# A change to a kernel

A Trainium2 kernel in raw Bass. Each change is traced through the code before it is run; then its result is given, and at the end why.

## The inputs

From the reference program:

~~~python
D_MODEL = 1024
BATCH = 1
SEQ = 256
DEPTH = 2
N_EVEN = (DEPTH + 1) // 2
N_ODD = DEPTH // 2
MEM_LEN = 256
NORM_EPS = 1e-6
MLA_HEADS = 8
MLA_NOPE = 64
MLA_ROPE = 32
MLA_QK = MLA_NOPE + MLA_ROPE
MLA_V = 64
MLA_Q_RANK = 384
MLA_KV_RANK = 256
ROPE_BASE = 10000.0
Q_BLOCK = 128
RW_HEADS = 8
RW_HEAD = 64
RW_DIM = RW_HEADS * RW_HEAD
RW_DECAY_LORA = 64
RW_AAA_LORA = 64
RW_GATE_LORA = 128
RW_LN_EPS = 64e-5
MLA_IN = MLA_Q_RANK + MLA_KV_RANK + MLA_ROPE
RW_IN = 3 * RW_DIM + RW_DECAY_LORA + RW_AAA_LORA + RW_GATE_LORA
EVEN_IN = MLA_IN + RW_IN
EVEN_MIX = MLA_HEADS * MLA_V + RW_DIM
SSM_INNER = 2 * D_MODEL
SSM_HEAD = 64
SSM_HEADS = SSM_INNER // SSM_HEAD
SSM_GROUPS = 4
SSM_STATE = 128
SSM_CONV = 4
SSM_CHUNK = 256
SSM_CONV_DIM = SSM_INNER + 2 * SSM_GROUPS * SSM_STATE
ODD_IN = SSM_INNER + SSM_CONV_DIM + SSM_HEADS
X_HEADS = 4
X_HEAD = 128
X_DIM = X_HEADS * X_HEAD
FFN_HIDDEN = -((-8 * D_MODEL) // (3 * 256)) * 256
EPS = 1e-6
CONV_WIDTH = 4
LRU_BLOCKS = 8
def setup_inputs(seed=0):
    out = dict(first_inputs(seed))
    for name, value in second_inputs(seed + 1).items():
        if name != "x":
            out[name + "_2"] = value
    return out
def setup_inputs(seed=0):
    import zlib
    import numpy as np
    out = dict(_drawn_inputs(seed))
    spreads = {}
    factors = {'mla_q_norm': 3.19,
     'mla_q_hnorm': 3.383,
     'mla_k_hnorm': 4.449,
     'xa_norm_x': 3.919,
     'xa_norm_mem': 2.769,
     'xa_q_hnorm': 3.499,
     'xa_k_hnorm': 3.944,
     'ln_mix_2': 2.69,
     'ln_ffn_2': 2.677,
     'e_lru_b_a_2': 8.0,
     'e_lru_b_i_2': 4.09,
     'e_q_norm_2': 8.0,
     'e_k_norm_2': 8.0,
     'e_sinks_2': 24.368,
     'o_out_norm_2': 21.594}
    for name, (base, spread) in spreads.items():
        noise = np.random.default_rng([zlib.crc32(name.encode()), seed]).standard_normal(out[name].shape)
        drawn = base * np.exp(spread * noise) if base else spread * noise
        out[name] = jnp.asarray(drawn.astype(out[name].dtype))
    for name, factor in factors.items():
        out[name] = (out[name] * factor).astype(out[name].dtype)
    return out
~~~

## The kernel

This version passes the check below. Parts that the changes do not touch are left out, as marked.

~~~python
from contextlib import ExitStack
import numpy as np
import concourse.bass as bass
from concourse import mybir
F32 = mybir.dt.float32
F32R = mybir.dt.float32r
I32 = mybir.dt.int32
U32 = mybir.dt.uint32
ALU = mybir.AluOpType
ACT = mybir.ActivationFunctionType
AX = mybir.AxisListType.X
P = 128
# ... lines 13 to 19 left out
BANKS = 8
BANK = 512
# ... lines 22 to 28 left out
def shape_constants():
# ... lines 30 to 41 left out
    row, col = p % 64, f[:, 0:64]
# ... lines 43 to 57 left out
    at, where = 0, {}
# ... lines 59 to 76 left out
    at, where = 0, {}
# ... lines 78 to 100 left out
        self.new_semaphore, self.engine, self.sem, self.count = new_semaphore, engine, None, 0
    def enter(self, stage):
        self.sem, self.count = self.new_semaphore(f"{stage}_{self.engine}_done"), 0
    def tick(self):
        self.count += 1
        return self.sem, 1
    def at(self):
        return self.sem, self.count
class Bank:
    def __init__(self, ap):
        self.ap, self.free = ap, None
class Slot:
    def __init__(self, ap, low, sem):
        self.ap, self.low, self.sem, self.loads, self.free, self.lent = ap, low, sem, 0, None, False
def build(nc, a, out, stages=None):
    with ExitStack() as ctx:
        def new_semaphore(name):
            return ctx.enter_context(nc.semaphore(name))
        def sb(name, cols, dt=F32):
            return ctx.enter_context(nc.sbuf_tensor(name, [P, cols], dt))
# ... lines 121 to 143 left out
        psum = ctx.enter_context(nc.psum_tensor("banks", [P, BANKS * BANK], F32))
# ... lines 145 to 155 left out
        def const(name):
            at, n = CONST_AT[name]
            return consts[:, at:at + n]
        ident = const("ident")
        banks = [Bank(psum[:, b * BANK:(b + 1) * BANK]) for b in range(BANKS)]
        turn = [0]
        def take_bank():
            turn[0] += 1
            return banks[(turn[0] - 1) % BANKS]
# ... lines 165 to 191 left out
        V, S, M, G = (Lane(new_semaphore, n) for n in ("vector", "scalar", "tensor", "gpsimd"))
        block = ctx.enter_context(nc.Block())
# ... lines 194 to 206 left out
            def _(dve):
                for due in unseen(dve, before):
                    dve.wait_ge(*due)
            @block.scalar
            def _(act):
                for due in unseen(act, before):
                    act.wait_ge(*due)
            @block.tensor
            def _(pe):
                for due in unseen(pe, before if tensor_too else None):
                    pe.wait_ge(*due)
            @block.gpsimd
            def _(pool):
                for due in unseen(pool, before):
                    pool.wait_ge(*due)
# ... lines 222 to 229 left out
                    def _(sp):
                        sp.dma_start(dst, src, allow_slow_non_contiguous=True).then_inc(self.sem, 16)
                    return dst
                @block.gpsimd
                def _(pool):
                    pool.dma_start(dst, src, allow_slow_non_contiguous=True).then_inc(self.sem, 16)
# ... lines 236 to 245 left out
        def pass_over_first_slot(loads):
            turn, used = slot_turn[0], 0
# ... lines 248 to 261 left out
            def _(sp):
                for due in unseen(sp, slot.free):
                    sp.wait_ge(*due)
                sp.dma_start(view, src.rearrange("(k p) n -> p k n", p=shape3[0])).then_inc(slot.sem, 16)
# ... lines 266 to 300 left out
        def transpose_split(src, n_k, ready, high, low, gain, gain_ready, between=None):
            for k0 in range(0, n_k, 2):
# ... lines 303 to 318 left out
                def _(act):
# ... lines 320 to 322 left out
                    for k in ks:
                        if gain is None:
                            act.copy(high[:, k, :], part(k)).then_inc(*S.tick())
# ... lines 326 to 342 left out
        def reciprocal_root(x, n, ready):
            @block.gpsimd
            def _(pool):
                for due in unseen(pool, ready):
                    pool.wait_ge(*due)
                pool.tensor_tensor(x, x, const("minus_half")[:, 0:n], ALU.pow).then_inc(*G.tick())
# ... lines 349 to 363 left out
            def _(dve):
                dve.wait_ge(*summed)
                dve.tensor_scalar(rstd, rstd, 1.0 / n, eps, ALU.mult, ALU.add).then_inc(*V.tick())
# ... lines 367 to 440 left out
        def split_piece(view, low_view, shape, landed, after=None):
# ... lines 442 to 446 left out
            def _(act):
                for due in unseen(act, landed, piece_free[at], after):
                    act.wait_ge(*due)
                act.copy(high, view).then_inc(*S.tick())
# ... lines 451 to 454 left out
                    def _(dve):
                        dve.wait_ge(*rounded)
                        dve.tensor_tensor(low_view, view, high.bitcast(F32), ALU.subtract).then_inc(*V.tick())
                    return V.at()
                @block.gpsimd
                def _(pool):
                    pool.wait_ge(*rounded)
                    pool.tensor_tensor(low_view, view, high.bitcast(F32), ALU.subtract).then_inc(*G.tick())
# ... lines 463 to 469 left out
        def project_parts(lhs, n_k, w, n_cols, ready, take, first_col=0, after=None, during={}):
# ... lines 471 to 491 left out
            for i, (c0, n, k0, k1) in enumerate(pieces):
                run_ahead(i, len(pieces), split_one, split, parts_ready)
                if k0 == 0:
                    two = [take_bank() for _ in range(TT)]
# ... lines 496 to 517 left out
        def project_few(parts, n, ready, dst, turned_sb=None):
# ... lines 519 to 531 left out
            def _(act):
                act.wait_ge(*have)
                act.copy(turned_sb[0:n, :], bank.ap[0:n, 0:T]).then_inc(*S.tick())
# ... lines 535 to 546 left out
            def _(dve):
                dve.wait_ge(*have)
                dve.tensor_copy(dst, bank2.ap[:, 0:TT * n].rearrange("p (t n) -> p t n", t=TT)).then_inc(*V.tick())
# ... lines 550 to 552 left out
        def copy_out(dst):
            def take(ps, mark, t, c0, n):
                flip[0] += 1
                if flip[0] % 2:
                    @block.scalar
                    def _(act):
                        act.wait_ge(*mark)
                        act.copy(dst[:, t, c0:c0 + n], ps).then_inc(*S.tick())
                    return S.at()
                @block.vector
                def _(dve):
                    dve.wait_ge(*mark)
                    dve.tensor_copy(dst[:, t, c0:c0 + n], ps).then_inc(*V.tick())
# ... lines 566 to 569 left out
            def _(dve):
                dve.wait_ge(*mark)
                dve.tensor_tensor(h[:, t, c0:c0 + n], h[:, t, c0:c0 + n], ps, ALU.add).then_inc(*V.tick())
# ... lines 573 to 591 left out
        def head_norm(x, n_heads, width, ready, gain, scratch):
            r, have = per_head_rstd(x, n_heads, width, ready, True, EPS, scratch)
            @block.vector
            def _(dve):
                dve.wait_ge(*have)
                dve.tensor_tensor(x, x, r.unsqueeze(2).to_broadcast([P, n_heads, width]), ALU.mult).then_inc(*V.tick())
                dve.wait_ge(*V.at())
                dve.tensor_tensor(x, x, gain.unsqueeze(1).to_broadcast([P, n_heads, width]), ALU.mult).then_inc(*V.tick())
# ... lines 600 to 615 left out
        def attention(q, k, v, heads, d, dv, scale, y, ready, mask=None, causal=False, sink=None):
# ... lines 617 to 620 left out
            def turn_qk(i):
# ... lines 622 to 634 left out
                def _(act):
                    for due in unseen(act, turned, qk_used.get(i - 2)):
                        act.wait_ge(*due)
                    act.copy(qk[0:d, :], bank.ap[0:d, :]).then_inc(*S.tick())
# ... lines 639 to 682 left out
            def turn_weights(i):
# ... lines 684 to 695 left out
                def _(pe):
                    for due in unseen(pe, bank.free, weights[i]):
                        pe.wait_ge(*due)
                    for kt in range(TT):
                        for t in range(TT):
                            at = kt * T + t * P
                            last = pe.transpose(bank.ap[:, at:at + P], b["p"][:, t * T + kt * P:t * T + (kt + 1) * P],
                                                ident)
# ... lines 704 to 707 left out
                def _(act):
                    for due in unseen(act, turned, pt_used.get(i - 2)):
                        act.wait_ge(*due)
                    act.copy(b["pt"], bank.ap).then_inc(*S.tick())
                bank.free = S.at()
                turned_p[i] = S.at()
            def values(i):
# ... lines 715 to 730 left out
                def _(dve):
# ... lines 732 to 734 left out
                    dve.tensor_tensor(y(i), bank.ap[:, 0:TT * dv].rearrange("p (t n) -> p t n", t=TT),
                                      sm["sum"].unsqueeze(2).to_broadcast([P, TT, dv]), ALU.mult).then_inc(*V.tick())
# ... lines 737 to 743 left out
        def paired_attention(qkv, H, KVH, N, scale, y, ready, mask, sink, during):
# ... lines 745 to 754 left out
            def _(pool):
                for due in unseen(pool, ready):
                    pool.wait_ge(*due)
                for t in range(TT):
                    pool.tensor_copy(twice[:, t].rearrange("p j (s n) -> p j s n", s=2),
                                     qkv[:, t, H * N:HK * N].rearrange("p (j n) -> p j n", n=N).unsqueeze(2).to_broadcast([P, KVH, 2, N])
                                     ).then_inc(*G.tick())
            doubled = G.at()
            def turn_keys():
                bank = take_bank()
                @block.tensor
                def _(pe):
                    for due in unseen(pe, bank.free, doubled):
                        pe.wait_ge(*due)
                    for j in range(KVH):
                        for t in range(TT):
                            last = pe.transpose(bank.ap[:, j * T + t * P:j * T + (t + 1) * P], twice[:, t, j, :], ident)
# ... lines 772 to 774 left out
                def _(act):
                    act.wait_ge(*turned)
                    act.copy(kT, bank.ap[:, 0:KVH * T].rearrange("p (j t) -> p j t", t=T)).then_inc(*S.tick())
                bank.free = S.at()
            def turn_queries(p):
                bank = take_bank()
                @block.tensor
                def _(pe):
                    for due in unseen(pe, bank.free, ready):
                        pe.wait_ge(*due)
                    for t in range(TT):
                        last = pe.transpose(bank.ap[:, t * P:(t + 1) * P], qkv[:, t, p * P:(p + 1) * P], ident)
# ... lines 787 to 789 left out
                def _(act):
# ... lines 791 to 793 left out
                    act.copy(qT[p % 2], bank.ap[:, 0:T]).then_inc(*S.tick())
                bank.free = S.at()
                copied[p] = S.at()
            def scores(p):
                two = [take_bank() for g in range(2)]
                @block.tensor
                def _(pe):
                    for due in unseen(pe, two[0].free, two[1].free, copied[p]):
                        pe.wait_ge(*due)
                    for t in range(TT):
                        for g in range(2):
                            last = pe.matmul(two[g].ap[:, t * T:(t + 1) * T], qT[p % 2][half[g], t * P:(t + 1) * P],
# ... lines 806 to 809 left out
                for g in range(2):
                    weigh(2 * p + g, two[g], have)
# ... lines 812 to 837 left out
            def turn_weights(i):
# ... lines 839 to 849 left out
                def _(pe):
                    for due in unseen(pe, bank.free, weights[i]):
                        pe.wait_ge(*due)
                    for kt in range(TT):
                        for t in range(kt, TT):
                            at = kt * T + t * P
                            last = pe.transpose(bank.ap[:, at:at + P], b["p"][:, t * T + kt * P:t * T + (kt + 1) * P],
                                                ident)
# ... lines 858 to 860 left out
                def _(act):
# ... lines 862 to 864 left out
                    act.copy(b["pt"][:, 0:T], bank.ap[:, 0:T]).then_inc(*S.tick())
                    act.copy(b["pt"][:, T + P:2 * T], bank.ap[:, T + P:2 * T]).then_inc(*S.tick())
                bank.free = S.at()
                turned_p[i] = S.at()
            def values(i):
# ... lines 870 to 883 left out
                def _(dve):
# ... lines 885 to 887 left out
                    dve.tensor_tensor(y(i), bank.ap[:, 0:TT * N].rearrange("p (t n) -> p t n", t=TT),
                                      sm["sum"].unsqueeze(2).to_broadcast([P, TT, N]), ALU.mult).then_inc(*V.tick())
# ... lines 890 to 898 left out
                    if 0 <= n - back < pairs:
                        for g in range(2):
                            step(2 * (n - back) + g)
                if n < len(during):
                    during[n]()
            return V.at()
        def invert(groups, during={}, clear=False):
            r4 = lambda ap: ap.rearrange("p (g n) -> p g n", g=4)
            wide = lambda ap: ap.unsqueeze(1).to_broadcast([P, 4, 64])
            sides = (slice(0, 64), slice(64, 128))
            col = lambda j: slice(j * 64, (j + 1) * 64)
            for g in groups:
                g["blocks"], g["blocks_t"], g["low"] = (g[name][:, 0:256] for name in ("X", "NL", "Y"))
                @block.vector
                def _(dve):
                    for due in unseen(dve, g["ready"]):
                        dve.wait_ge(*due)
                    for b in sides:
                        dve.tensor_tensor(r4(g["blocks_t"])[b], g["NT"][b, :, b],
                                          const("pair64")[b].unsqueeze(1).to_broadcast([64, 4, 64]), ALU.mult).then_inc(*V.tick())
                    dve.wait_ge(*V.at())
                    dve.tensor_tensor(r4(g["blocks_t"]), r4(g["blocks_t"]), wide(const("ident64")), ALU.add).then_inc(*V.tick())
                g["turned"] = V.at()
            if clear:
                for g in groups:
                    @block.vector
                    def _(dve):
                        dve.memset(r4(g["XT"])[64:128, :, 0:64], 0.0).then_inc(*V.tick())
                    g["cleared"] = V.at()
            for g in groups:
                bank = take_bank()
                @block.tensor
                def _(pe):
                    for due in unseen(pe, bank.free, g["turned"]):
                        pe.wait_ge(*due)
                    for j in range(4):
                        for b in sides:
                            last = pe.matmul(bank.ap[b, col(j)], g["blocks_t"][b, col(j)], ident[b, b], start=True, stop=True)
                    last.then_inc(*M.tick())
                turned = M.at()
                @block.scalar
                def _(act):
                    for due in unseen(act, g["ready"]):
                        act.wait_ge(*due)
# ... lines 943 to 999 stand in the diff
            for g in groups:
                bank = take_bank()
                @block.tensor
                def _(pe):
                    for due in unseen(pe, bank.free, g["have"]):
                        pe.wait_ge(*due)
                    for j in range(4):
                        for b in sides:
                            last = pe.matmul(bank.ap[b, col(j)], g["blocks"][b, col(j)], ident[b, b], start=True, stop=True)
                    last.then_inc(*M.tick())
                turned = M.at()
                @block.scalar
                def _(act):
                    for due in unseen(act, g.get("cleared")):
                        act.wait_ge(*due)
                    act.wait_ge(*turned)
                    for b in (lower, upper):
                        act.copy(r4(g["XT"])[b, :, b], r4(bank.ap[b, 0:256])).then_inc(*S.tick())
                bank.free = g["turned"] = S.at()
                bank = take_bank()
                @block.tensor
                def _(pe):
                    for due in unseen(pe, bank.free):
                        pe.wait_ge(*due)
                    for j in range(4):
                        last = pe.matmul(bank.ap[lower, col(j)], g["NT"][upper, j, lower], g["blocks"][upper, col(j)], start=True, stop=True)
                    last.then_inc(*M.tick())
                have = M.at()
                @block.vector
                def _(dve):
                    dve.wait_ge(*have)
                    dve.tensor_copy(g["low"][lower, :], bank.ap[lower, 0:256]).then_inc(*V.tick())
                bank.free = g["low_have"] = V.at()
            for g in groups:
                bank = take_bank()
                @block.tensor
                def _(pe):
                    for due in unseen(pe, bank.free, g["low_have"], g["turned"]):
                        pe.wait_ge(*due)
                    for j in range(4):
                        last = pe.matmul(bank.ap[upper, col(j)], g["low"][lower, col(j)], r4(g["XT"])[lower, j, lower], start=True, stop=True)
                    last.then_inc(*M.tick())
                have = M.at()
                @block.vector
                def _(dve):
                    dve.wait_ge(*have)
                    dve.tensor_copy(r4(g["XT"])[upper, :, lower], r4(bank.ap[upper, 0:256])).then_inc(*V.tick())
                bank.free = V.at()
                g["have"] = [V.at(), g["turned"], g.get("cleared")]
        def mla_and_rwkv():
# ... lines 1050 to 1076 left out
            def _(dve):
                dve.wait_ge(rest_sem, 16)
            @block.scalar
            def _(act):
                act.wait_ge(rest_sem, 16)
            @block.tensor
            def _(pe):
                pe.wait_ge(rest_sem, 16)
            @block.gpsimd
            def _(pool):
                pool.wait_ge(rest_sem, 16)
# ... lines 1088 to 1100 left out
            def _(dve):
# ... lines 1102 to 1107 left out
                for t in range(TT):
                    dve.tensor_scalar(ang[:, t, :], const("inv_freq"), posf[:, t:t + 1], None, ALU.mult).then_inc(*V.tick())
# ... lines 1110 to 1128 left out
            def _(act):
                act.wait_ge(*reduced)
                for x in tables:
                    act.activation(x, x, ACT.Sin).then_inc(*S.tick())
# ... lines 1133 to 1158 left out
            def _(pool):
                for due in unseen(pool, kv_have):
                    pool.wait_ge(*due)
                for t in range(TT):
                    pool.tensor_copy(kh[t][:, :, 0:NO], kvh[t][:, :, 0:NO]).then_inc(*G.tick())
                    pool.tensor_copy(kh[t][:, :, NO:HD], proj[:, t, QR + KVR:MI].unsqueeze(1).to_broadcast([P, H, RO])
# ... lines 1165 to 1168 left out
            for xh in (qh, kh):
                for t in range(TT):
                    cos, sin = (x[:, t, :].unsqueeze(1).to_broadcast([P, H, 16]) for x in tables)
# ... lines 1172 to 1174 left out
            attention(lambda t, i: qh[t][:, i, :], lambda t, i: kh[t][:, i, :], lambda t, i: kvh[t][:, i, NO:128],
                      H, HD, 64, HD ** -0.5, lambda i: y[:, :, i * 64:(i + 1) * 64], rotated,
                      mask=const("causal"), causal=True)
# ... lines 1178 to 1194 left out
            def _(sp):
                for due in unseen(sp, have):
                    sp.wait_ge(*due)
# ... lines 1198 to 1208 left out
        def rwkv_shift(p, have):
# ... lines 1210 to 1212 left out
            wide = p.shape[2]
            prev = slot.ap[:, 0:TT * wide].rearrange("p (t n) -> p t n", t=TT)
# ... lines 1215 to 1217 left out
            def _(dve):
                for due in unseen(dve, slot.free):
                    dve.wait_ge(*due)
                dve.memset(prev[0:1, 0, :], 0.0).then_inc(*V.tick())
# ... lines 1222 to 1230 left out
            def write(par, mu):
                @block.vector
                def _(dve):
# ... lines 1234 to 1239 left out
                    dve.tensor_tensor(prev, prev, mu.unsqueeze(1).to_broadcast([P, TT, wide]), ALU.mult).then_inc(*V.tick())
# ... lines 1241 to 1244 left out
        def rwkv(p, y, keep, loaded, memory_half):
# ... lines 1246 to 1304 left out
            def _(dve):
                for t in range(TT):
                    dve.wait_ge(M.at()[0], products - TT + 1 + t)
                    dve.tensor_copy(gate[:, t, :], lora_banks[2 * TT + t].ap).then_inc(*V.tick())
# ... lines 1309 to 1313 left out
            def _(act):
                act.wait_ge(*have)
                act.activation(decay, decay, ACT.Sigmoid).then_inc(*S.tick())
                act.activation(lr, lr, ACT.Sigmoid).then_inc(*S.tick())
# ... lines 1318 to 1324 left out
            def _(dve):
                dve.wait_ge(*sig)
                dve.tensor_scalar(decay, decay, -float(np.exp(-0.5)), None, ALU.mult).then_inc(*V.tick())
# ... lines 1328 to 1350 left out
            def _(pool):
                pool.wait_ge(*keys_have)
                pool.tensor_tensor(rk, r, k, ALU.mult).then_inc(*G.tick())
            unscaled_read = G.at()
            @block.gpsimd
            def _(pool):
                pool.wait_ge(*unscaled_read)
                pool.tensor_tensor(rk, rk, both_tiles(r_k), ALU.mult).then_inc(*G.tick())
            rk_have = G.at()
            @block.vector
            def _(dve):
                dve.wait_ge(*root)
                dve.tensor_tensor(by_head(kk), by_head(kk), norm.unsqueeze(2).to_broadcast([P, TT * H, N]),
                                  ALU.mult).then_inc(*V.tick())
            have_kk = V.at()
            up, down = room3(TT, RW), room3(TT, RW)
            for t in range(TT):
                bank = take_bank()
                @block.tensor
                def _(pe):
                    for due in unseen(pe, bank.free, log_decay):
                        pe.wait_ge(*due)
                    pe.matmul(bank.ap, const("upto_mid"), decay[:, t, :], start=True, stop=True).then_inc(*M.tick())
# ... lines 1374 to 1388 left out
            def _(act):
                act.wait_ge(*excl)
                act.activation(scratch, scratch, ACT.Exp).then_inc(*S.tick())
# ... lines 1392 to 1405 left out
            def _(act):
                act.wait_ge(*have)
                act.activation(carry, bank.ap[:, 0:H // 2], ACT.Exp).then_inc(*S.tick())
# ... lines 1409 to 1426 left out
            def _(dve):
                for due in unseen(dve, scaled, carried):
                    dve.wait_ge(*due)
                dve.tensor_copy(small2, carry).then_inc(*V.tick())
# ... lines 1431 to 1445 left out
            for t in range(TT):
                groups = [dict(work[g], mv=work[g]["TTm"].rearrange("p (h n) -> p h n", h=4)) for g in range(2)]
                copied = []
                def turn_pair(i):
# ... lines 1450 to 1460 left out
                    def _(act):
                        for due in unseen(act, turned, idle[0], idle[1], scaled):
                            act.wait_ge(*due)
                        act.copy(tv[:, i, :], bank.ap).then_inc(*S.tick())
                    bank.free = S.at()
                    copied.append(S.at())
                def pair_scores(i):
                    one = [tv[half[g], i, :] for g in range(2)]
                    two = [take_bank() for g in range(2)]
# ... lines 1470 to 1479 left out
                    for g in range(2):
                        @block.vector
                        def _(dve):
                            for due in unseen(dve, have, idle[g]):
                                dve.wait_ge(*due)
                            dve.tensor_tensor(groups[g]["mv"][:, i, :], two[g].ap, const("quad"), ALU.mult).then_inc(*V.tick())
# ... lines 1486 to 1494 left out
                for g, w in enumerate(groups):
# ... lines 1496 to 1510 left out
                    def _(act):
                        act.wait_ge(*have)
                        act.copy(w["rhs"], bank.ap[:, 0:256]).then_inc(*S.tick())
# ... lines 1514 to 1521 left out
                for g, w in enumerate(groups):
# ... lines 1523 to 1535 left out
                    def _(act):
                        act.wait_ge(*have)
                        act.copy(w["sa"], bank.ap[:, 0:256]).then_inc(*S.tick())
                    bank.free = w["sa_have"] = S.at()
                for g, w in enumerate(groups):
# ... lines 1541 to 1564 left out
                    def _(act):
                        act.wait_ge(*have)
                        act.copy(by_side[:, t, g], bank.ap[:, 0:256].rearrange("p (j n) -> p j n", n=N)).then_inc(*S.tick())
# ... lines 1568 to 1589 left out
            wide = lambda x: x.unsqueeze(2).to_broadcast([P, H, N])
            @block.vector
            def _(dve):
# ... lines 1593 to 1599 left out
                for t in range(TT):
                    dve.tensor_tensor(yh[t], yh[t], wide(sv[:, t, :]), ALU.subtract).then_inc(*V.tick())
# ... lines 1602 to 1610 left out
            def _(dve):
                dve.wait_ge(*root)
                for t in range(TT):
                    dve.tensor_tensor(yh[t], yh[t], wide(sv[:, t, :]), ALU.mult).then_inc(*V.tick())
                    dve.tensor_tensor(sh[t], vh[t], wide(bv[:, t, :]), ALU.mult).then_inc(*V.tick())
# ... lines 1616 to 1733 left out
            def _(act):
                act.wait_ge(*have)
                act.activation(e, e, ACT.Exp, scale=-1.0).then_inc(*S.tick())
# ... lines 1737 to 1739 left out
            def _(dve):
                dve.wait_ge(*have)
                dve.tensor_scalar(w, e, 1.0, None, ALU.add).then_inc(*V.tick())
# ... lines 1743 to 1745 left out
            def _(act):
                act.wait_ge(*have)
                act.activation(lw, w, ACT.Ln).then_inc(*S.tick())
# ... lines 1749 to 1774 left out
        def mamba():
            INNER, NH, HDM, GR, NS = 2048, 32, 64, 4, 128
# ... lines 1777 to 1806 left out
            wide = lambda r: r.unsqueeze(1).to_broadcast([P, TT, NH])
# ... lines 1808 to 1874 left out
                def _(act):
                    act.wait_ge(*have)
                    act.activation(dst, raw[b], ACT.Silu).then_inc(*S.tick())
                raw_free[b] = S.at()
                return S.at()
            def turn(c, ready):
# ... lines 1881 to 1890 left out
                def _(act):
                    act.wait_ge(*turned)
                    act.copy(xdt[:, :, c * P:(c + 1) * P], bank.ap[:, 0:T].rearrange("p (t n) -> p t n", t=TT)).then_inc(*S.tick())
# ... lines 1894 to 1907 left out
            def step_sizes():
                @block.vector
                def _(dve):
                    for due in unseen(dve, dt_have):
                        dve.wait_ge(*due)
                    dve.tensor_tensor(dt, dt, wide(dtb), ALU.add).then_inc(*V.tick())
                biased = V.at()
                @block.scalar
                def _(act):
                    act.activation(alog, alog, ACT.Exp).then_inc(*S.tick())
# ... lines 1918 to 1928 left out
            def group_products(g, ready):
# ... lines 1930 to 1938 left out
                def _(act):
# ... lines 1940 to 1942 left out
                    act.copy(cb[g % 2], bank.ap[:, 0:384]).then_inc(*S.tick())
# ... lines 1944 to 1946 left out
            def decays(p):
# ... lines 1948 to 1959 left out
                def _(dve):
# ... lines 1961 to 1963 left out
                    for e in range(2):
                        i, s, at = 2 * p + e, seg[b][e], e * T
                        dve.scalar_tensor_tensor(out=s[:, 0:P], in0=spread.ap[:, at:at + P], scalar=cum["ap"][:, 0, i:i + 1],
                                                 in1=const("after_neg"), op0=ALU.subtract, op1=ALU.add).then_inc(*V.tick())
# ... lines 1968 to 2035 left out
            def gate_tile(n, i):
# ... lines 2037 to 2039 left out
                def _(act):
                    act.wait_ge(*mark)
                    act.copy(z[:, i, :], bank.ap[:, 0:T]).then_inc(*S.tick())
# ... lines 2043 to 2052 left out
            def group_root(g):
# ... lines 2054 to 2067 left out
                def _(dve):
                    dve.wait_ge(*have)
                    dve.tensor_scalar(small_r[:, :, g], bank.ap[:, 0:TT], 1.0 / 512, EPS, ALU.mult, ALU.add).then_inc(*V.tick())
                bank.free = mean = V.at()
                @block.gpsimd
                def _(pool):
                    pool.wait_ge(*mean)
                    pool.tensor_tensor(small_r[:, :, g], small_r[:, :, g], const("minus_half")[:, 0:TT], ALU.pow).then_inc(*G.tick())
# ... lines 2076 to 2174 left out
        def cumulate(x, n, ready, cumT=None):
# ... lines 2176 to 2179 left out
            def _(pe):
# ... lines 2181 to 2184 left out
                pe.matmul(bank.ap[:, n:2 * n], const("upto"), x[:, 1, :], start=False, stop=True).then_inc(*M.tick())
            have = M.at()
            @block.vector
            def _(dve):
                dve.wait_ge(*have)
                dve.tensor_copy(cum, bank.ap[:, 0:2 * n].rearrange("p (t n) -> p t n", t=TT)).then_inc(*V.tick())
# ... lines 2191 to 2203 left out
            def _(dve):
                dve.wait_ge(*have)
                dve.tensor_copy(cumT[0:n, :], bank.ap[0:n, 0:T]).then_inc(*V.tick())
            bank.free = V.at()
            return {"ap": cumT, "ready": V.at()}, {"ap": cum, "ready": copied}
        def cross(layer):
# ... lines 2210 to 2225 left out
            def _(dve):
                for due in unseen(dve, params_landed):
                    dve.wait_ge(*due)
                dve.tensor_tensor(gains, gq, gk, ALU.mult).then_inc(*V.tick())
# ... lines 2230 to 2233 left out
            def take(ps, mark, t, c0, n):
# ... lines 2235 to 2244 left out
                def _(dve):
                    dve.wait_ge(*have)
                    dve.tensor_tensor(qt, qt, r.unsqueeze(2).to_broadcast([P, H, N]), ALU.mult).then_inc(*V.tick())
# ... lines 2248 to 2253 left out
            for j in range(0, H, 2):
# ... lines 2255 to 2266 left out
                def _(act):
                    act.wait_ge(*turned)
                    act.copy(kT[:, j:j + 2, :], bank.ap.rearrange("p (i t) -> p i t", t=T)).then_inc(*S.tick())
# ... lines 2270 to 2273 left out
            def turn_query(i):
# ... lines 2275 to 2287 left out
                def _(act):
# ... lines 2289 to 2291 left out
                    act.copy(b["q"], bank.ap[:, 0:T]).then_inc(*S.tick())
# ... lines 2293 to 2332 left out
            def turn_weights(i):
# ... lines 2334 to 2347 left out
                def _(act):
# ... lines 2349 to 2351 left out
                    act.copy(b["pt"], bank.ap).then_inc(*S.tick())
# ... lines 2353 to 2366 left out
                def _(dve):
                    dve.wait_ge(*have)
                    dve.tensor_copy(yT[:, i, :], bank.ap[:, 0:T]).then_inc(*V.tick())
# ... lines 2370 to 2408 left out
            def _(dve):
                dve.wait_ge(*have)
                for t in range(TT):
                    dve.tensor_scalar(mem[:, t, :], mem[:, t, :], rstd[:, t:t + 1], None, ALU.mult).then_inc(*V.tick())
# ... lines 2413 to 2443 left out
        def memory_product(layer, half, ready, after):
            lhs = (xT, memT)[layer]
            slot, view, _, landed = load_weights(a["xa_wkv"][layer][:, half * 512:(half + 1) * 512], (P, KD, 512))
            def product(t):
# ... lines 2448 to 2456 left out
                def take():
                    @block.scalar
                    def _(act):
                        for due in unseen(act, have, after):
                            act.wait_ge(*due)
                        act.copy(memory_kv[:, layer, t, half * 512:(half + 1) * 512], bank.ap).then_inc(*S.tick())
# ... lines 2463 to 2483 left out
                def _(dve):
                    dve.wait_ge(*mark)
                    dve.tensor_tensor(h[:, t, c], h[:, t, c], ps, ALU.add).then_inc(*V.tick())
# ... lines 2487 to 2532 left out
        def ffn_front(stage, gain, src):
# ... lines 2534 to 2543 left out
            def begin(after):
# ... lines 2545 to 2552 left out
                def _(act):
# ... lines 2554 to 2556 left out
                    for n in range(2):
                        c = slice(n * 2048, (n + 1) * 2048)
                        act.copy(high[:, c], ring[:, c]).then_inc(up_high, 1)
# ... lines 2560 to 2613 left out
        def swiglu(stage, src, n_pairs):
# ... lines 2615 to 2723 left out
            def _(act):
                def up_parts(i, b):
# ... lines 2726 to 2728 left out
                    for n in range(2):
                        c = slice(n * 2048, (n + 1) * 2048)
                        act.copy(high[b][:, c], units[b][:, c]).then_inc(up_high, 1)
                def body(i, first, count):
                    for j in range(count):
# ... lines 2734 to 2741 left out
                        act.copy(hh[j], hid[j]).then_inc(hh_done, 1)
                        if j % 2 == (1 if count == 4 else 0):
                            act.wait_ge(down_landed[b], i * 16 + 16)
                            act.copy(high[b][:, 4096:6144], units[b][:, 4096:6144]).then_inc(down_high, 1)
# ... lines 2746 to 2791 left out
        def experts_by_tile():
            E, FE, C = 8, 3584, 512
            NC = FE // C
# ... lines 2795 to 2825 left out
            def _(pool):
                pool.dma_start(out_rows.rearrange("(t p) d -> p t d", p=P), h).then_inc(sems["sum_landed"], 16)
# ... lines 2828 to 2830 left out
            def _(dve):
                dve.wait_ge(*normed)
                dve.wait_ge(*par_row.landed())
                dve.tensor_tensor(rows, rows, g_row.unsqueeze(1).to_broadcast([P, TT, D]), ALU.mult).then_inc(*V.tick())
            rows_have = V.at()
            @block.scalar
            def _(act):
                act.wait_ge(*rows_have)
                act.dma_start(a["moe_rows"].rearrange("(t p) d -> p t d", p=P), rows).then_inc(sems["rows_stored"], 16)
            logits, gates, chosen = room3(TT, E), room3(TT, E), room3(TT, E)
            best, second = room3(TT, E), room3(TT, E)
            index, rank = room(TT * E, U32).rearrange("p (t e) -> p t e", t=TT), room3(TT, E)
# ... lines 2843 to 2856 left out
            def _(dve):
# ... lines 2858 to 2863 left out
                for t in range(TT):
                    dve.max_index(index[:, t, :], best[:, t, :], logits[:, t, :]).then_inc(*V.tick())
# ... lines 2866 to 2869 left out
            def _(act):
                act.wait_ge(*have)
                act.activation(w2, w2, ACT.Exp).then_inc(*S.tick())
            have = S.at()
            @block.vector
            def _(dve):
                dve.wait_ge(*have)
                dve.tensor_copy(rank, index).then_inc(*V.tick())
# ... lines 2878 to 2895 left out
            def _(pe):
# ... lines 2897 to 2903 left out
                pe.matmul(bank.ap[:, 2 * E:3 * E], const("ones"), chosen[:, 1, :], start=False, stop=True).then_inc(*M.tick())
# ... lines 2905 to 2943 left out
            def _(dve):
# ... lines 2945 to 2950 left out
                dve.tensor_reduce(token[:, 0:1], const("before"), AX, ALU.add).then_inc(*V.tick())
# ... lines 2952 to 2959 left out
                dve.tensor_copy(carried[:, :, 0:1], token.unsqueeze(2)).then_inc(*V.tick())
# ... lines 2961 to 3007 left out
                dve.tensor_tensor(slot_of, slot_of, token.unsqueeze(2).to_broadcast([P, TT, TILES]), ALU.add).then_inc(*V.tick())
# ... lines 3009 to 3016 left out
                for t in range(TT):
                    dve.tensor_scalar(pick[:, t, :], const("ramp"), slot_of[:, t, 0:1], None, ALU.is_equal).then_inc(*V.tick())
# ... lines 3019 to 3024 left out
            G_, U_, D_ = range(3)
# ... lines 3026 to 3029 left out
            SUBS = 4 * len(pieces)
# ... lines 3031 to 3126 left out
            def _(act):
# ... lines 3128 to 3138 left out
                def body(i, first):
                    for m in range(SUBS):
# ... lines 3141 to 3153 left out
                        for cc in range(NC):
# ... lines 3155 to 3159 left out
                            turned_at = end[G_, cc + 1] + 4 if cc < NC - 1 else SUBS - 1
# ... lines 3161 to 3172 left out
            def _(dve):
# ... lines 3174 to 3177 left out
                def body(i, first):
                    for m in range(SUBS):
# ... lines 3180 to 3184 left out
                        for cc in range(NC):
# ... lines 3186 to 3191 left out
                            turned_at = end[G_, cc + 1] + 4 if cc < NC - 1 else SUBS - 1
# ... lines 3193 to 3257 left out
            def _(dve):
                dve.memset(blocks_a, 0.0).then_inc(*V.tick())
                dve.memset(blocks_i, 0.0).then_inc(*V.tick())
# ... lines 3261 to 3272 left out
            def _(sp):
                sp.wait_ge(*zeroed)
# ... lines 3275 to 3295 left out
            def _(dve):
                for due in unseen(dve, params_landed):
                    dve.wait_ge(*due)
                dve.tensor_scalar(lam, lam, -1.0, None, ALU.mult).then_inc(*V.tick())
# ... lines 3300 to 3302 left out
                def _(act):
                    act.wait_ge(*mark)
                    act.activation(gate[:, i, :], ps, ACT.Gelu_apprx_tanh).then_inc(*S.tick())
# ... lines 3306 to 3366 left out
                def _(act):
                    act.wait_ge(*have)
                    act.activation(root, root, ACT.Sqrt).then_inc(*S.tick())
# ... lines 3370 to 3398 left out
        def deltanet():
# ... lines 3400 to 3416 left out
            wide = lambda r: r.unsqueeze(1).to_broadcast([P, TT, H])
            r4 = lambda ap: ap.rearrange("p (g n) -> p g n", g=4)
# ... lines 3419 to 3500 left out
                def _(dve):
                    dve.wait_ge(*have)
                    dve.tensor_scalar(r[:, i, :], bank.ap[:, 0:TT], times, times * EPS, ALU.mult, ALU.add).then_inc(*V.tick())
# ... lines 3504 to 3521 left out
                def _(dve):
                    dve.wait_ge(*have)
                    dve.tensor_tensor(qkT[:, i, :], done[b], bank.ap[:, 0:T], ALU.mult).then_inc(*V.tick())
# ... lines 3525 to 3533 left out
            def turn(i):
# ... lines 3535 to 3546 left out
                def _(act):
                    act.wait_ge(*turned)
                    act.copy(v[:, :, (i - 16) * P:(i - 15) * P], bank.ap[:, 0:T].rearrange("p (t n) -> p t n", t=TT)).then_inc(*S.tick())
# ... lines 3550 to 3615 left out
            def token_product(n, lhs, ready, take):
# ... lines 3617 to 3620 left out
                two = marks["banks"]
# ... lines 3622 to 3640 left out
                def _(act):
                    act.wait_ge(*mark)
                    act.activation(gab[:, t, c0:c0 + n], ps, ACT.Silu).then_inc(*S.tick())
# ... lines 3644 to 3715 left out
                    def _(act):
                        act.wait_ge(*have)
                        act.activation(w["DT"], w["DT"], ACT.Exp).then_inc(*S.tick())
# ... lines 3719 to 3744 left out
                        dve.scalar_tensor_tensor(out=w["NT"], in0=bk.ap, scalar=-1.0, in1=w["DS"], op0=ALU.mult,
                                                 op1=ALU.mult).then_inc(*V.tick())
                        dve.tensor_tensor(w["QK"], bq.ap, w["DT"], ALU.mult).then_inc(*V.tick())
                        dve.wait_ge(*V.at())
                        dve.tensor_tensor(w["NT"], w["NT"], bb.ap, ALU.mult).then_inc(*V.tick())
# ... lines 3750 to 3864 left out
        def _(dve):
            dve.memset(squares[:, 0:1], 0.0).then_inc(*V.tick())
# ... lines 3867 to 3874 left out
        def _(dve):
            dve.wait_ge(const_sem, 32)
            for due in unseen(dve, x_landed):
                dve.wait_ge(*due)
        @block.tensor
        def _(pe):
            pe.wait_ge(const_sem, 32)
        @block.gpsimd
        def _(pool):
            pool.wait_ge(const_sem, 32)
# ... lines 3885 to 3900 left out
        last = [lane.at() for lane in (V, S, M, G) if lane.count]
        @block.sync
        def _(sp):
            for due in unseen(sp, last):
                sp.wait_ge(*due)
            sp.wait_ge(expert_sums["landed"], 16)
# ... lines 3907 to 3911 left out
    columns, rows = laid_out_params(inputs)
# ... lines 3913 to 3923 left out
~~~

## The check

Each version is built for the chip and then run in the instruction-level simulator with its race detector on. The run must end, and the outputs must be finite and agree with the reference within bounds. A version can fail by a data race, a semaphore race, a deadlock, NaN or inf, wrong values, a read of memory that it has not written, or a refusal by the build. The simulator fills memory that was never written with NaN and refuses most reads of bytes that still belong to an earlier tile. The race detector takes semaphore waits and drains, with what follows from them, as order. Queue order serves between TensorE's matmuls and transposes, except in the row-tile case below; on another engine it does not order a compute instruction's write after an earlier compute instruction's read, whatever the distance. It also counts as data races, when nothing orders them, two engines on one PSUM bank and 32-partition quadrant, reads included; two matmuls from different row tiles of one tiling mode into one bank and quadrant; and two Pool instructions in which different Q7 cores both read or both write the same 16 partitions, the cores being counted from each operand's start partition. A wait on an engine's compute instruction covers its earlier compute instructions. Most reads of SBUF or PSUM bytes last written under another tensor's name are refused, padding included.

## Change 1, to the kernel above

~~~diff
--- before.py
+++ after.py
@@ -943,57 +943,69 @@
                     act.wait_ge(*turned)
                     act.copy(g["blocks"], bank.ap[:, 0:256]).then_inc(*S.tick())
                 bank.free = g["have"] = S.at()
+            side_of = lambda j: sides[j % 2]
+            turned_at = lambda j, b: slice((j // 2 * 2 + b) * 64, (j // 2 * 2 + b + 1) * 64)
+            low_at = lambda j, b: slice((b * 2 + j // 2) * 64, (b * 2 + j // 2 + 1) * 64)
+            def take_two_banks():
+                turn[0] += turn[0] % 2
+                two = [take_bank() for _ in range(2)]
+                at = banks.index(two[0]) * BANK
+                both_banks = psum[:, at:at + 2 * BANK].rearrange("p (b n) -> p b n", b=2)[:, :, 0:P].rearrange("p b (q n) -> p b q n", q=2)
+                return two, both_banks
+            in_turn = [(j + (j + b) % 2, b) for j in (0, 2) for b in (0, 1)] + [(j + (j + b + 1) % 2, b) for j in (0, 2) for b in (0, 1)]
             for n, s in enumerate(LEVELS):
                 for g in groups:
-                    if n:
-                        bank = take_bank()
-                        @block.tensor
-                        def _(pe):
-                            for due in unseen(pe, bank.free, g["have"]):
-                                pe.wait_ge(*due)
-                            for j in range(4):
-                                for b in sides:
-                                    last = pe.matmul(bank.ap[b, col(j)], g["blocks"][b, col(j)], ident[b, b], start=True, stop=True)
-                            last.then_inc(*M.tick())
-                        turned = M.at()
-                        @block.scalar
-                        def _(act):
-                            act.wait_ge(*turned)
-                            act.copy(g["blocks_t"], bank.ap[:, 0:256]).then_inc(*S.tick())
-                        bank.free = g["turned"] = S.at()
                     bank = take_bank()
                     @block.tensor
                     def _(pe):
                         for due in unseen(pe, bank.free, g["have"]):
                             pe.wait_ge(*due)
-                        for j in range(4):
-                            for b in sides:
-                                last = pe.matmul(bank.ap[b, col(j)], g["NT"][b, j, b], g["blocks"][b, col(j)], start=True, stop=True)
+                        for p in range(2):
+                            pair = slice(p * P, (p + 1) * P)
+                            last = pe.transpose(bank.ap[:, pair], g["blocks"][:, pair], ident)
+                        last.then_inc(*M.tick())
+                    turned = M.at()
+                    @block.scalar
+                    def _(act):
+                        act.wait_ge(*turned)
+                        act.copy(g["blocks_t"], bank.ap[:, 0:256]).then_inc(*S.tick())
+                    bank.free = g["turned"] = S.at()
+                    two, both_banks = take_two_banks()
+                    @block.tensor
+                    def _(pe):
+                        for due in unseen(pe, two[0].free, two[1].free):
+                            pe.wait_ge(*due)
+                        for j, k in in_turn:
+                            b = sides[k]
+                            last = pe.matmul(two[k].ap[side_of(j), col(j // 2)], g["NT"][b, j, b], g["blocks"][b, col(j)],
+                                             start=True, stop=True)
                         last.then_inc(*M.tick())
                     have = M.at()
                     @block.vector
                     def _(dve):
                         dve.wait_ge(*have)
-                        dve.tensor_tensor(r4(g["low"]), r4(bank.ap[:, 0:256]), wide(const(f"level{s}")), ALU.mult).then_inc(*V.tick())
-                    bank.free = g["low_have"] = V.at()
+                        dve.tensor_tensor(g["low"].rearrange("p (b q n) -> p b q n", b=2, q=2), both_banks,
+                                          const(f"level{s}").unsqueeze(1).unsqueeze(1).to_broadcast([P, 2, 2, 64]), ALU.mult).then_inc(*V.tick())
+                    two[0].free = two[1].free = g["low_have"] = V.at()
                 for g in groups:
-                    bank = take_bank()
+                    two, both_banks = take_two_banks()
                     @block.tensor
                     def _(pe):
-                        for due in unseen(pe, bank.free, g["low_have"], g["turned"]):
+                        for due in unseen(pe, two[0].free, two[1].free, g["low_have"], g["turned"]):
                             pe.wait_ge(*due)
-                        for j in range(4):
-                            for b in sides:
-                                last = pe.matmul(bank.ap[b, col(j)], g["blocks_t"][b, col(j)], g["low"][b, col(j)], start=True, stop=True)
+                        for j, k in in_turn:
+                            last = pe.matmul(two[j % 2].ap[sides[k], col(j // 2)], g["blocks_t"][side_of(j), turned_at(j, k)],
+                                             g["low"][side_of(j), low_at(j, k)], start=True, stop=True)
                         last.then_inc(*M.tick())
                     have = M.at()
+                    by_head_side = g["blocks"].rearrange("p (q h n) -> p h q n", q=2, h=2)
                     @block.vector
                     def _(dve):
                         for due in unseen(dve, g["have"]):
                             dve.wait_ge(*due)
                         dve.wait_ge(*have)
-                        dve.tensor_tensor(g["blocks"], g["blocks"], bank.ap[:, 0:256], ALU.add).then_inc(*V.tick())
-                    bank.free = g["have"] = V.at()
+                        dve.tensor_tensor(by_head_side, by_head_side, both_banks, ALU.add).then_inc(*V.tick())
+                    two[0].free = two[1].free = g["have"] = V.at()
                 if n in during:
                     during[n]()
             upper, lower = sides
~~~

### Trace

1. The diff, in order.
   - New helpers: `side_of`, `turned_at`, `low_at`, `take_two_banks` (advances `turn[0]` to even, then takes two neighbouring banks with a view `both_banks` over 128 columns of each), and the order list `in_turn`.
   - The `if n:` block is replaced by two full 128x128 transposes at every level, n = 0 included. They go into one bank, and a ScalarE copy fills `g["blocks_t"]`.
   - The NT product moves from one bank to two, chosen by operand side `k`. The masked VectorE write of `g["low"]` becomes 4-D.
   - The second product uses two banks, chosen by `j % 2`. The add into `g["blocks"]` goes through `by_head_side`.
   - No semaphore or buffer is new.

2. Does `in_turn` cover everything once? The first comprehension gives (0,0), (1,1), (2,0), (3,1). The second gives (1,0), (0,1), (3,0), (2,1). That is all eight (head, side) pairs.

3. Transpose layout. For pair `p`, `pe.transpose(bank.ap[:, pair], g["blocks"][:, pair], ident)` puts blocks[r, p*128+c] at partition c, column p*128+r. Head 2p therefore lies in partitions 0-63 and head 2p+1 in 64-127, with side k at columns p*128+k*64. `turned_at(3, 1)` is slice(192, 256) on `side_of(3)`, partitions 64-127, which is pair 1, side 1, odd head. `turned_at(0, 1)` is 64:128 on partitions 0-63. Both name the right blocks. The source was written over all 128 partitions and 256 columns by `act.copy(g["blocks"], bank.ap[:, 0:256])`.

4. At n = 0 `blocks_t` already held NT·pair64 + ident in the side-by-side layout. Is that needed later? Its one reader is the initial matmul that makes `blocks`; the new copy then rewrites it from the transpose of `blocks`. The values are equal and the layout is the new one that the second product expects.

5. First product, orientation and place. (j,k) = (1,0) reads `g["NT"]` and `g["blocks"]` at partitions 0-63, so both operands share a row tile, and writes two[0] at partitions 64-127, columns 0:64. (2,1) reads partitions 64-127 and writes two[1], partitions 0-63, columns 64:128. For each bank k, heads 0 and 2 fill the lower half and 1 and 3 the upper half, so all 128 partitions by 128 columns are written before VectorE reads. Starts of 0 and 64 are legal row and column tile positions.

6. Can two row tiles meet in one bank and quadrant? The Trainium skill's PSUM page makes that a collision. In the first product the bank index is `k`, and the operands lie in `sides[k]`, so bank 0 sees only row tile 0 and bank 1 only row tile 64. In the second the bank is `two[j % 2]` and the operands lie in `side_of(j)`; again one row tile per bank. Sharing between columns of one bank is harmless to values: every matmul has `start=True, stop=True`, so clearing the written bits loses no partial sum.

7. `low` layout. VectorE writes low[p, b*128+q*64+n] from bank b, column q*64+n. `low_at(j, b)` is (b*2 + j//2)*64: for (3,1) it is 192:256, matching b = 1, q = 1, on partitions 64-127. For (1,0) it is 0:64. The mask moves to another partition half: head 0, side 1 now sits in partitions 0-63 where it used to sit in 64-127. The constants are built with `row, col = p % 64, f[:, 0:64]`, which points to masks that repeat in each half; the exact line forming `level{s}` is left out.

8. Second product. lhsT is the transpose of block (j,k) with K on the partitions of `side_of(j)`, and rhs is `low` on the same partitions, so the output is block times low, as before. It lands in two[j%2], partitions of side k, column q = j//2. `by_head_side` has h = j%2 outermost, then q, so element (h,q,n) of `blocks` is column q*128+h*64+n = (2q+h)*64+n. That matches bank h, column q*64+n. The add restores the old layout used after the loop by `g["blocks"][b, col(j)]`.

9. Operand rules. Each VectorE instruction has only one PSUM tensor input (`both_banks`), with `const` or `blocks` from SBUF. The patterns have at most three free dimensions: [2,2,64] with zero steps in the mask, and steps 64, 128, 1 in `by_head_side`. Output and input of the in-place add are one same pattern. The two-bank read starts at an even bank, at most bank 6, so `at + 2*BANK` ends at 4096 columns or earlier. `banks.index` compares by identity, since `Bank` defines no equality.

10. Waits on PE. The old NT product waited for `g["have"]`; the new one waits only for the two bank frees. The transpose just before it on the same queue waits for `g["have"]`, so `blocks` is complete when it reads. The second product keeps `g["low_have"]` and `g["turned"]`; the latter is now ScalarE's copy at every level.

11. Writes over earlier reads. ScalarE rewrites `blocks_t` after `act.wait_ge(*turned)`, an M count later than the previous level's second product, or than the initial matmul at n = 0. VectorE rewrites `low` after an M count later than the last read of `low`. The add into `blocks` waits for the second product, after both the transpose and the NT product in program order; the Trainium skill's TensorE page says that matmuls complete in that order. After the loop, `g["low"][lower, :]` is rewritten after a still later M wait.

12. Bank rotation. With turn at 0: the transpose takes bank 0, turn 1 becomes 2, then banks 2 and 3; turn is 4. The second group takes 4, then 6 and 7; the second products take 0,1 and 2,3. Reuse of 0 waits for `bank.free = g["turned"] = S.at()`, and of 2 and 3 for `g["low_have"]`. From an odd start, such as 5, `turn[0] += turn[0] % 2` after the transpose takes turn 6 on unchanged. A skipped bank keeps its old free mark.

13. Could something else hold a bank while the rotation wraps? For two groups a level now moves up to 12 places instead of 6. `memory_product` has a separate `take()`, and `token_product` uses `marks["banks"]`. If a `during` step left a bank unread until a later level, its `free` mark would be stale when reused. The calls to `invert`, and those bodies, are left out; nothing printed shows such a hold, so this stays an open risk and not a finding.

14. Weighing. Layout, row tiles, operands and waits inside `invert` all agree, and no fault is met in the printed lines. The riskiest new access is the pair of row tiles running together; `two[k].ap` with `sides[k]`, and `two[j % 2].ap` with `side_of(j)`, keep each bank to one row tile. The remaining doubt is the faster bank rotation across `during`, which would show as a data race. The forecast is a pass.

Verdict before the run: it passes the check (chance of passing: 71 in 100).

### Result

The version passed the check. It also gave the right result on a Trainium2 chip.

## Why change 1 passed

A near version failed with a data race:

~~~text
PsumBankConflict: PSUM bank conflict (core 0): PE WRITE(banks) and the earlier PE WRITE(banks) both use PSUM bank 7, partitions 64-95, and nothing orders them: the earlier instruction is PE instruction #536 and engine PE is only synchronized with PE instructions through #522. PSUM collision: two Tensor Engine matmuls from different row tiles (stationary operands at SBUF partitions 64 and 0, tiling mode 64x64) write the same PSUM bank quadrant (partitions 64-127 and 64-127) without ordering. The PE array runs different row tiles of one tiling mode concurrently; on trn2 this is NRT error 1004 (PSUM_COLLISION) at 4 or more fp32 columns per matmul and silently wrong sums at 1-2 columns.
[cut]
~~~

From that version to this one (the hunks that bear on the fault; one other is left out):

~~~diff
--- before.py
+++ after.py
@@ -946,4 +946,11 @@
             side_of = lambda j: sides[j % 2]
             turned_at = lambda j, b: slice((j // 2 * 2 + b) * 64, (j // 2 * 2 + b + 1) * 64)
+            low_at = lambda j, b: slice((b * 2 + j // 2) * 64, (b * 2 + j // 2 + 1) * 64)
+            def take_two_banks():
+                turn[0] += turn[0] % 2
+                two = [take_bank() for _ in range(2)]
+                at = banks.index(two[0]) * BANK
+                both_banks = psum[:, at:at + 2 * BANK].rearrange("p (b n) -> p b n", b=2)[:, :, 0:P].rearrange("p b (q n) -> p b q n", q=2)
+                return two, both_banks
             in_turn = [(j + (j + b) % 2, b) for j in (0, 2) for b in (0, 1)] + [(j + (j + b + 1) % 2, b) for j in (0, 2) for b in (0, 1)]
             for n, s in enumerate(LEVELS):
@@ -964,12 +971,12 @@
                         act.copy(g["blocks_t"], bank.ap[:, 0:256]).then_inc(*S.tick())
                     bank.free = g["turned"] = S.at()
-                    bank = take_bank()
+                    two, both_banks = take_two_banks()
                     @block.tensor
                     def _(pe):
-                        for due in unseen(pe, bank.free):
+                        for due in unseen(pe, two[0].free, two[1].free):
                             pe.wait_ge(*due)
                         for j, k in in_turn:
                             b = sides[k]
-                            last = pe.matmul(bank.ap[side_of(j), turned_at(j, k)], g["NT"][b, j, b], g["blocks"][b, col(j)],
+                            last = pe.matmul(two[k].ap[side_of(j), col(j // 2)], g["NT"][b, j, b], g["blocks"][b, col(j)],
                                              start=True, stop=True)
                         last.then_inc(*M.tick())
@@ -978,18 +985,19 @@
                     def _(dve):
                         dve.wait_ge(*have)
-                        dve.tensor_tensor(r4(g["low"]), r4(bank.ap[:, 0:256]), wide(const(f"level{s}")), ALU.mult).then_inc(*V.tick())
-                    bank.free = g["low_have"] = V.at()
+                        dve.tensor_tensor(g["low"].rearrange("p (b q n) -> p b q n", b=2, q=2), both_banks,
+                                          const(f"level{s}").unsqueeze(1).unsqueeze(1).to_broadcast([P, 2, 2, 64]), ALU.mult).then_inc(*V.tick())
+                    two[0].free = two[1].free = g["low_have"] = V.at()
                 for g in groups:
-                    bank = take_bank()
+                    two, both_banks = take_two_banks()
                     @block.tensor
                     def _(pe):
-                        for due in unseen(pe, bank.free, g["low_have"], g["turned"]):
+                        for due in unseen(pe, two[0].free, two[1].free, g["low_have"], g["turned"]):
                             pe.wait_ge(*due)
                         for j, k in in_turn:
-                            at = turned_at(j, k)
-                            last = pe.matmul(bank.ap[sides[k], col(j)], g["blocks_t"][side_of(j), at], g["low"][side_of(j), at],
-                                             start=True, stop=True)
+                            last = pe.matmul(two[j % 2].ap[sides[k], col(j // 2)], g["blocks_t"][side_of(j), turned_at(j, k)],
+                                             g["low"][side_of(j), low_at(j, k)], start=True, stop=True)
                         last.then_inc(*M.tick())
                     have = M.at()
+                    by_head_side = g["blocks"].rearrange("p (q h n) -> p h q n", q=2, h=2)
                     @block.vector
                     def _(dve):
~~~

The order `in_turn` mixes the two row tiles with no wait between them, so the choice of bank decides. The Trainium skill's PSUM page gives the deciding rule: two TensorE writes from different row tiles of one tiling mode into one bank and quadrant collide, and nothing in the hardware orders them.

The near version wrote all eight products to one `bank`. In its first product, (3,1) has its operands in partitions 64-127 and (1,0) in partitions 0-63, and both write partitions 64-127 through `bank.ap[side_of(j), turned_at(j, k)]`. Its second product has the same fault: (1,1) and (0,1) both write `bank.ap[sides[k], col(j)]` from row tiles 64 and 0. The message reports exactly such a pair, stationary operands at 64 and 0 meeting in bank 7. It does not name the product; likely the first, which runs earlier. Disjoint columns do not help.

In the passing version, `two[k].ap[side_of(j), col(j // 2)]` with operands in `sides[k]`, and `two[j % 2].ap[sides[k], col(j // 2)]` with operands in `side_of(j)`, give each bank one row tile only. `low_at` then addresses `g["low"]` in its bank-first layout.

The trace in hindsight. The forecast was right. Step 6 decided it: bank chosen by operand side, so each bank sees one row tile. Step 7 rested on the left-out line forming `level{s}`, and step 13 on left-out calls and `during` bodies. The pass settles both for the tested inputs: the masks fit the new halves, and no race arose from the faster rotation.

To carry over. When matmuls from different row tiles of one tiling mode are interleaved, list for each one the operand's start partition, the output bank and the output quadrant, and check that no bank and quadrant receives two of these row tiles without a wait or an explicit drain between them.
